# Re-pipelining of the QKV and attention phase: projection prologue, order of post-processing and attention, and PSUM bank layout of the scores

A Trainium2 kernel in Tile, reviewed for correctness before it was run.

## The reference

~~~python
import jax, jax.numpy as jnp
from jax import lax
import numpy as np
D_MODEL = 1024
BATCH = 1
SEQ = 1024
DEPTH = 1
EPS = 1e-6
POOL_WINDOWS = (2, 4, 8, 16)
N_POOL_GROUPS = len(POOL_WINDOWS)
POOL_WIDTH = D_MODEL // 2
POOL_GC = POOL_WIDTH // N_POOL_GROUPS
HEAD_DIM = 64
N_Q_HEADS = (D_MODEL // 2) // HEAD_DIM
N_KV_HEADS = 2
GROUP = N_Q_HEADS // N_KV_HEADS
ATTN_WIDTH = N_Q_HEADS * HEAD_DIM
KV_WIDTH = N_KV_HEADS * HEAD_DIM
WINDOW = 128
BLOCK = 128
NEG_INF = -1e30
ROPE_THETA = 500000.0
ROT_DIM = HEAD_DIM // 4
N_BRANCHES = 2
GATE_WIDTH = N_BRANCHES * D_MODEL
IN_SPLITS = (POOL_WIDTH, POOL_WIDTH + ATTN_WIDTH, POOL_WIDTH + ATTN_WIDTH + KV_WIDTH,
             POOL_WIDTH + ATTN_WIDTH + 2 * KV_WIDTH)
IN_WIDTH = POOL_WIDTH + ATTN_WIDTH + 2 * KV_WIDTH + GATE_WIDTH
D_FF = 4 * D_MODEL
kernel_name = "hybrid_pool_swa_sink_gated_block"
def _rmsnorm(x, g):
    xf = x.astype(jnp.float32)
    r = lax.rsqrt(jnp.mean(xf * xf, axis=-1, keepdims=True) + EPS)
    return (xf * r * g.astype(jnp.float32)).astype(x.dtype)
def _partial_rotary(t, cos, sin):
    half = ROT_DIM // 2
    t1 = t[..., :half]
    t2 = t[..., half:ROT_DIM]
    c = cos[None, :, None, :].astype(t.dtype)
    s = sin[None, :, None, :].astype(t.dtype)
    return jnp.concatenate([t1 * c - t2 * s, t2 * c + t1 * s, t[..., ROT_DIM:]], axis=-1)
def _multiscale_pool(u, w_pool, pool_scale):
    B, S, _ = u.shape
    uf = u.astype(jnp.float32)
    cs = jnp.pad(jnp.cumsum(uf, axis=1), ((0, 0), (1, 0), (0, 0)))
    t = jnp.arange(S)
    pooled = []
    for gi, w in enumerate(POOL_WINDOWS):
        c = cs[..., gi * POOL_GC:(gi + 1) * POOL_GC]
        upper = c[:, 1:]
        lower = jnp.pad(c[:, :S + 1 - w], ((0, 0), (w - 1, 0), (0, 0)))
        count = jnp.minimum(t + 1, w).astype(jnp.float32)[None, :, None]
        pooled.append((upper - lower) / count)
    pooled = jnp.stack(pooled, axis=2)
    diff = (pooled - uf.reshape(B, S, N_POOL_GROUPS, POOL_GC)).astype(u.dtype)
    mixed = jnp.einsum('bsgc,gcd->bsgd', diff, w_pool)
    return mixed.reshape(B, S, POOL_WIDTH) * pool_scale
def _sliding_window_sink_attention(q, k, v, sinks):
    B, S = q.shape[0], q.shape[1]
    nb = S // BLOCK
    qb = q.reshape(B, nb, BLOCK, N_KV_HEADS, GROUP, HEAD_DIM)
    def with_prev(t):
        tb = t.reshape(B, nb, BLOCK, N_KV_HEADS, HEAD_DIM)
        prev = jnp.pad(tb[:, :-1], ((0, 0), (1, 0), (0, 0), (0, 0), (0, 0)))
        return jnp.concatenate([prev, tb], axis=2)
    kk = with_prev(k)
    vv = with_prev(v)
    scale = HEAD_DIM ** -0.5
    s = jnp.einsum('bnqhgd,bnkhd->bnhgqk', qb, kk).astype(jnp.float32) * scale
    qi = jnp.arange(BLOCK)[:, None]
    kj = jnp.arange(2 * BLOCK)[None, :]
    rel = qi + BLOCK - kj
    band = (rel >= 0) & (rel < WINDOW)
    has_prev = (jnp.arange(nb) > 0)[:, None, None] | (kj >= BLOCK)[None]
    valid = band[None] & has_prev
    s = jnp.where(valid[None, :, None, None], s, NEG_INF)
    sink = jnp.broadcast_to(sinks.astype(jnp.float32).reshape(1, 1, N_KV_HEADS, GROUP, 1, 1),
                            s.shape[:-1] + (1,))
    p = jax.nn.softmax(jnp.concatenate([s, sink], axis=-1), axis=-1)[..., :-1]
    o = jnp.einsum('bnhgqk,bnkhd->bnqhgd', p.astype(v.dtype), vv)
    return o.reshape(B, S, ATTN_WIDTH)
def setup_inputs(seed: int = 0) -> dict:
    key = jax.random.key(seed)
    ks = jax.random.split(key, 16)
    nrm = jax.random.normal
    f32 = jnp.float32
    def gain(k):
        return 1.0 + 0.1 * nrm(k, (DEPTH, D_MODEL), f32)
    return {
        "x": nrm(ks[0], (BATCH, SEQ, D_MODEL), f32),
        "g_mix_pre": gain(ks[1]),
        "w_in": nrm(ks[2], (DEPTH, D_MODEL, IN_WIDTH), f32) * D_MODEL ** -0.5,
        "b_in": 0.02 * nrm(ks[3], (DEPTH, IN_WIDTH), f32),
        "w_pool": nrm(ks[4], (DEPTH, N_POOL_GROUPS, POOL_GC, POOL_GC), f32) * POOL_GC ** -0.5,
        "pool_scale": 1.0 + 0.1 * nrm(ks[5], (DEPTH, POOL_WIDTH), f32),
        "attn_sinks": 0.5 * nrm(ks[6], (DEPTH, N_Q_HEADS), f32),
        "w_branch_pool": nrm(ks[7], (DEPTH, POOL_WIDTH, D_MODEL), f32) * POOL_WIDTH ** -0.5,
        "w_branch_attn": nrm(ks[8], (DEPTH, ATTN_WIDTH, D_MODEL), f32) * ATTN_WIDTH ** -0.5,
        "w_out": nrm(ks[9], (DEPTH, D_MODEL, D_MODEL), f32) * D_MODEL ** -0.5,
        "g_mix_post": gain(ks[10]),
        "g_mlp_pre": gain(ks[11]),
        "w_up": nrm(ks[12], (DEPTH, D_MODEL, D_FF), f32) * D_MODEL ** -0.5,
        "w_down": nrm(ks[13], (DEPTH, D_FF, D_MODEL), f32) * D_FF ** -0.5,
        "g_mlp_post": gain(ks[14]),
    }
def reference(x, g_mix_pre, w_in, b_in, w_pool, pool_scale, attn_sinks, w_branch_pool,
              w_branch_attn, w_out, g_mix_post, g_mlp_pre, w_up, w_down, g_mlp_post):
    B, S, _ = x.shape
    pos = jnp.arange(S, dtype=jnp.float32)
    inv_freq = ROPE_THETA ** (-jnp.arange(0, ROT_DIM, 2, dtype=jnp.float32) / ROT_DIM)
    ang = pos[:, None] * inv_freq[None, :]
    cos, sin = jnp.cos(ang), jnp.sin(ang)
    for l in range(DEPTH):
        h = _rmsnorm(x, g_mix_pre[l])
        proj = jnp.einsum('bsd,de->bse', h, w_in[l]) + b_in[l]
        u_pool, q, k, v, gates = jnp.split(proj, IN_SPLITS, axis=-1)
        y_pool = _multiscale_pool(u_pool, w_pool[l], pool_scale[l])
        q = _partial_rotary(q.reshape(B, S, N_Q_HEADS, HEAD_DIM), cos, sin)
        k = _partial_rotary(k.reshape(B, S, N_KV_HEADS, HEAD_DIM), cos, sin)
        v = v.reshape(B, S, N_KV_HEADS, HEAD_DIM)
        y_attn = _sliding_window_sink_attention(
            q.reshape(B, S, N_KV_HEADS, GROUP, HEAD_DIM), k, v, attn_sinks[l])
        g = jax.nn.sigmoid(gates.astype(jnp.float32)).astype(x.dtype)
        g_pool, g_attn = g[..., :D_MODEL], g[..., D_MODEL:]
        merged = (g_pool * jnp.einsum('bsc,cd->bsd', y_pool, w_branch_pool[l])
                  + g_attn * jnp.einsum('bsc,cd->bsd', y_attn, w_branch_attn[l]))
        mix = jnp.einsum('bsd,de->bse', merged, w_out[l])
        x = x + _rmsnorm(mix, g_mix_post[l])
        h2 = _rmsnorm(x, g_mlp_pre[l])
        ff = jnp.einsum('bsf,fd->bsd',
                        jnp.square(jax.nn.relu(jnp.einsum('bsd,df->bsf', h2, w_up[l]))), w_down[l])
        x = x + _rmsnorm(ff, g_mlp_post[l])
    return x
_drawn_inputs = setup_inputs
def setup_inputs(seed=0):
    import zlib
    import numpy as np
    out = dict(_drawn_inputs(seed))
    spreads = {}
    factors = {'b_in': 3.3, 'attn_sinks': 8.0}
    for name, (base, spread) in spreads.items():
        noise = np.random.default_rng([zlib.crc32(name.encode()), seed]).standard_normal(out[name].shape)
        drawn = base * np.exp(spread * noise) if base else spread * noise
        out[name] = __import__('jax').numpy.asarray(drawn.astype(out[name].dtype))
    for name, factor in factors.items():
        out[name] = (out[name] * factor).astype(out[name].dtype)
    return out
~~~

## The kernel before

This version deadlocked:

~~~text
DeadlockException: Deadlock detected!
Tile qt_91_513 (needed by I-514, InstTensorCopy from kernel.py::74) is waiting for a slot of tag 'qt' of pool 'ap' (bufs=2); all of that tag's slots are held by qt_81_471, qt_86_492.
Tile at_115_653 (needed by I-654, InstMatmult from kernel.py::198) is waiting for a slot of tag 'at' of pool 'ps' (bufs=4); all of that tag's slots are held by at_101_598, at_113_647, at_89_506, at_94_527.
Tile qkv_177_1110 (needed by I-1111, InstTensorScalarPtr from kernel.py::159) is waiting for a slot of tag 'qkv' of pool 'ap' (bufs=2); all of that tag's slots are held by qkv_125_752, qkv_151_931.
Tile mm_297_1781 (needed by I-1783, InstMatmult from kernel.py::271) is waiting for a slot of tag 'mm' of pool 'ps' (bufs=4); all of that tag's slots are held by mm_175_1060, mm_176_1061, mm_284_1699, mm_285_1700.
Tile wh_340_2041 (needed by I-2043, InstTensorCopy from kernel.py::74) is waiting for a slot of tag 'wh' of pool 'wp' (bufs=6); all of that tag's slots are held by wh_295_1777, wh_296_1778, wh_309_1862, wh_310_1863, wh_324_1950, wh_325_1951.
Tile st_351_2159 (needed by I-2160, InstDMACopy from kernel.py::263) is waiting for a slot of tag 'st' of pool 'st' (bufs=3); all of that tag's slots are held by st_279_1688, st_339_2039, st_345_2099.
If the tiles on a line above must be live at the same time, raise bufs= for their tag or give some of them another tag.
  line 557, in kernel: with tile.TileContext(nc) as tc:
~~~

~~~python
import numpy as np
from contextlib import ExitStack
import concourse.bass as bass
import concourse.tile as tile
from concourse import mybir
from concourse._compat import with_exitstack
F32 = mybir.dt.float32
F32R = mybir.dt.float32r
AF = mybir.ActivationFunctionType
ALU = mybir.AluOpType
AX = mybir.AxisListType
P = 128
S = 1024
D = 1024
NT = S // P
NK = D // P
EPS = 1e-6
NEG = -1e30
WINDOWS = (2, 4, 8, 16)
NH = 8
HD = 64
ROT = 16
THETA = 500000.0
F = 4096
NF = F // P
HEAD_ORDER = (0, 4, 1, 5, 2, 6, 3, 7)
C_ID = 0
C_MASK = C_ID + P
C_COS = C_MASK + 2 * P
C_SIN = C_COS + NT * 8
C_CNT = C_SIN + NT * 8
C_N = C_CNT + 16
V_G = 0
V_BU = V_G + 8
V_BG = V_BU + 4
V_PS = V_BG + 16
V_N = V_PS + 4
@with_exitstack
def block_kernel(ctx: ExitStack, tc, xt, x, consts, vecs, sinks, b_qkv, g_post, g_mlp, g_mlp_post,
                 w_qkv, w_u, w_g, w_pool, w_bp, w_ba, w_o, w_up, w_dn, x1_dram, out):
    nc = tc.nc
    act, dve, pool, pe = nc.scalar, nc.vector, nc.gpsimd, nc.tensor
    cp = ctx.enter_context(tc.tile_pool(name="cp", bufs=1))
    bcp = ctx.enter_context(tc.tile_pool(name="bcp", bufs=2))
    st = ctx.enter_context(tc.tile_pool(name="st", bufs=3))
    wp = ctx.enter_context(tc.tile_pool(name="wp", bufs=6))
    sp = ctx.enter_context(tc.tile_pool(name="sp", bufs=3))
    ps = ctx.enter_context(tc.tile_pool(name="ps", bufs=4, space=bass.MemoryType.PSUM))
    cnt = [0]
    def nm(s):
        cnt[0] += 1
        return f"{s}_{cnt[0]}"
    def stage(shape):
        return st.tile([P] + shape, F32, tag="st", name=nm("st"))
    def wslot(shape):
        return wp.tile([P] + shape, F32R, tag="wh", name=nm("wh"))
    yp_pool = tc.tile_pool(name="yy", bufs=4, side="right")
    yy = yp_pool.__enter__()
    ap_pool = tc.tile_pool(name="ap", bufs=1)
    ap_ = ap_pool.__enter__()
    def at(tag, bufs, shape, dt=F32):
        return ap_.tile([P] + shape, dt, tag=tag, name=nm(tag), bufs=bufs)
    def g32(shape):
        return gp.tile([P] + shape, F32, tag="g", name=nm("g"))
    def gr(shape):
        return gp.tile([P] + shape, F32R, tag="g", name=nm("gr"))
    def bank(tag, shape=None):
        return ps.tile([P] + (shape or [512]), F32, tag=tag, name=nm(tag))
    def small(n=8, tag="sm"):
        return sp.tile([P, n], F32, tag=tag, name=nm(tag))
    def f32(ap):
        return ap.bitcast(F32)
    def split(hi, lo, src):
        act.copy(hi, src)
        dve.tensor_tensor(lo, src, f32(hi), ALU.subtract)
    def rsqrt(out_r, ms, n):
        s = small()
        act.activation(s[:, :n], ms, AF.Sqrt)
        r = small()
        dve.reciprocal(r[:, :n], s[:, :n])
        t = small()
        dve.tensor_tensor(t[:, :n], r[:, :n], r[:, :n], ALU.mult)
        dve.tensor_tensor(t[:, :n], t[:, :n], ms, ALU.mult)
        dve.tensor_scalar(t[:, :n], t[:, :n], -0.5, 1.5, ALU.mult, ALU.add)
        dve.tensor_tensor(out_r, r[:, :n], t[:, :n], ALU.mult)
    cst = cp.tile([P, C_N], F32, name="cst")
    vec = cp.tile([P, V_N], F32, name="vec")
    snk = cp.tile([P, NH], F32, name="snk")
    nsnk = cp.tile([P, NH], F32, name="nsnk")
    ss = cp.tile([P, NT], F32, name="ss")
    r1 = cp.tile([P, NT], F32, name="r1")
    ident = cst[:, C_ID:C_ID + P]
    mask = cst[:, C_MASK:C_MASK + 2 * P]
    def bcast(src, n):
        t = bcp.tile([P, 1024], F32, tag="bc", name=nm("bc"))
        nc.sync.dma_start(t[:, :n], src.unsqueeze(0).broadcast_to([P, n]))
        return t
    xpool = tc.tile_pool(name="xp", bufs=16, side="right", reuse_waits="tile")
    xp = xpool.__enter__()
    xhi, xlo = [], []
    wq, wkv = [], []
    nc.sync.dma_start(vec, vecs)
    def mm_qkv(n, k, bq, bkv):
        q, kv = wq[k], wkv[k // 2]
        for xs, parts in ((xhi[k], (0, 1)), (xlo[k], (0,))):
            l = xs[:, n * P:(n + 1) * P]
            for h in parts:
                first = k == 0 and xs is xhi[k] and h == 0
                last = k == NK - 1 and xs is xlo[k]
                pe.matmul(bq, l, q[:, h, :], start=first, stop=last)
                pe.matmul(bkv[:, :256], l, kv[:, h, k % 2, :], start=first, stop=last)
    banks = [(bank("at" if n < 2 else "mm"), bank("at" if n < 2 else "mm")) for n in range(4)]
    for k in range(NK):
        xs = stage([S])
        nc.sync.dma_start(xs, xt[k])
        ws = stage([768])
        nc.sync.dma_start(ws, w_qkv[k])
        hi = xp.tile([P, S], F32R, tag="x", name=nm("xhi"))
        lo = xp.tile([P, S], F32R, tag="x", name=nm("xlo"))
        gk = vec[:, V_G + k:V_G + k + 1]
        q = wslot([2, 512]) if k < 6 else at("wq", 6, [2, 512], F32R)
        if k % 2 == 0:
            wkv.append(at("wq", 6, [2, 2, 256], F32R))
        kv = wkv[-1]
        act.activation(hi, xs, AF.Identity, scale=gk)
        dve.scalar_tensor_tensor(lo, xs, gk, f32(hi), ALU.mult, ALU.subtract)
        split(q[:, 0, :], q[:, 1, :], ws[:, :512])
        split(kv[:, 0, k % 2, :], kv[:, 1, k % 2, :], ws[:, 512:])
        xhi.append(hi)
        xlo.append(lo)
        wq.append(q)
        for n in range(4):
            mm_qkv(n, k, *banks[n])
    nc.sync.dma_start(cst, consts)
    nc.sync.dma_start(snk, sinks.unsqueeze(0).broadcast_to([P, NH]))
    bq_b = bcast(b_qkv, 768)
    dve.tensor_scalar(nsnk, snk, -1.0, None, ALU.mult)
    for half in range(2):
        for n in range(4 * half, 4 * half + 4):
            xs = stage([S])
            nc.sync.dma_start(xs, x[n])
            act.activation(xs, xs, AF.Square, accum_out=ss[:, n:n + 1])
        hs = slice(4 * half, 4 * half + 4)
        ms = small()
        dve.tensor_scalar(ms[:, :4], ss[:, hs], 1.0 / D, EPS, ALU.mult, ALU.add)
        rsqrt(r1[:, hs], ms[:, :4], 4)
    khi = at("khi", 1, [S], F32R)
    klo = at("klo", 1, [S], F32R)
    vall = at("v", 1, [NT, P])
    y = [[None, None], [None, None]]
    for th in range(2):
        for kh in range(2):
            y[th][kh] = yy.tile([P, 2, 512], F32, tag="y", name=nm("y"))
    qts = {}
    def post_qkv(n, bq, bkv):
        tf = at("qkv", 2, [1024])
        t = tf[:, :768].rearrange("p (h d) -> p h d", d=HD)
        rn = r1[:, n:n + 1]
        dve.scalar_tensor_tensor(tf[:, :512], bq, rn, bq_b[:, :512], ALU.mult, ALU.add)
        dve.scalar_tensor_tensor(tf[:, 512:768], bkv[:, :256], rn, bq_b[:, 512:768], ALU.mult, ALU.add)
        act.copy(vall[:, n, :], tf[:, 640:768])
        c = cst[:, C_COS + 8 * n:C_COS + 8 * n + 8].unsqueeze(1).unsqueeze(1).broadcast_to([P, 10, 2, 8])
        s = cst[:, C_SIN + 8 * n:C_SIN + 8 * n + 8].unsqueeze(1).unsqueeze(1).broadcast_to([P, 10, 2, 8])
        rot = t[:, :10, :ROT].rearrange("p h (a b) -> p h a b", a=2)
        a = tf[:, 768:928].rearrange("p (h a b) -> p h a b", a=2, b=8)
        b = sp.tile([P, 10, 2, 8], F32, tag="rb", name=nm("rb"), bufs=1)
        pool.tensor_tensor(a, rot, c, ALU.mult)
        pool.tensor_tensor(b, rot, s, ALU.mult)
        pool.tensor_tensor(rot[:, :, 0, :], a[:, :, 0, :], b[:, :, 1, :], ALU.subtract)
        pool.tensor_tensor(rot[:, :, 1, :], a[:, :, 1, :], b[:, :, 0, :], ALU.add)
        bt, bk = bank("at"), bank("at")
        for m in range(4):
            pe.transpose(bt[:, m * P:(m + 1) * P], tf[:, m * P:(m + 1) * P], ident)
        pe.transpose(bk[:, :P], tf[:, 512:640], ident)
        qt = at("qt", 2, [2, 512], F32R)
        split(qt[:, 0, :], qt[:, 1, :], bt)
        ks = slice(n * P, (n + 1) * P)
        split(khi[:, ks], klo[:, ks], bk[:, :P])
        qts[n] = qt
    def attention(n):
        qt = qts.pop(n)
        k0 = max(n - 1, 0) * P
        nkb = 2 if n else 1
        nk = nkb * P
        msk = mask[:, 2 * P - nk:].unsqueeze(1).broadcast_to([P, 2, nk])
        nmx, es, den = small(), small(), small()
        pvs = None
        for g in range(2):
            s4 = at("s4", 4, [4, 256])
            for i in range(2):
                m = 2 * g + i
                b = bank("at", [2, 256])
                for kv in range(2):
                    r = slice(kv * HD, (kv + 1) * HD)
                    qh = qt[r, 0, m * P:(m + 1) * P]
                    ql = qt[r, 1, m * P:(m + 1) * P]
                    o = b[:, kv, :nk]
                    pe.matmul(o, qh, khi[r, k0:k0 + nk], start=True, stop=False)
                    pe.matmul(o, qh, klo[r, k0:k0 + nk], start=False, stop=False)
                    pe.matmul(o, ql, khi[r, k0:k0 + nk], start=False, stop=True)
                dve.scalar_tensor_tensor(s4[:, 2 * i:2 * i + 2, :nk], b[:, :, :nk], HD ** -0.5, msk,
                                         ALU.mult, ALU.add)
            gs = slice(4 * g, 4 * g + 4)
            dve.reduce_max(nmx[:, gs], s4[:, :, :nk], AX.X, negate=True)
            dve.tensor_tensor(nmx[:, gs], nmx[:, gs], nsnk[:, gs], ALU.min)
            dve.tensor_tensor(es[:, gs], snk[:, gs], nmx[:, gs], ALU.add)
            act.activation(es[:, gs], es[:, gs], AF.Exp)
            for j in range(4):
                h = 4 * g + j
                act.activation(s4[:, j, :nk], s4[:, j, :nk], AF.Exp, bias=nmx[:, h:h + 1],
                               accum_out=den[:, h:h + 1])
            pt = at("pt", 2, [4, 2, P])
            for i in range(2):
                b = bank("at", [2, 2, P])
                for jj in range(2):
                    for kb in range(nkb):
                        pe.transpose(b[:, jj, kb, :], s4[:, 2 * i + jj, kb * P:(kb + 1) * P], ident)
                if i:
                    dve.tensor_copy(pt[:, 2:4, :nkb, :], b[:, :, :nkb, :])
                else:
                    act.copy(pt[:, 0:2, :nkb, :], b[:, :, :nkb, :])
            if g == 0:
                pvs = bank("at", [NH, HD])
            for j in range(4):
                h = 4 * g + j
                for kb in range(nkb):
                    vb = k0 // P + kb
                    pe.matmul(pvs[:, h, :], pt[:, j, kb, :], vall[:, vb, (h % 2) * HD:(h % 2 + 1) * HD],
                              start=kb == 0, stop=kb == nkb - 1)
        rec = small()
        dve.tensor_tensor(den, den, es, ALU.add)
        dve.reciprocal(rec, den)
        o = at("o", 1, [NH, HD])
        dve.tensor_tensor(o, pvs, rec.unsqueeze(2).broadcast_to([P, NH, HD]), ALU.mult)
        of = o.rearrange("p h d -> p (h d)")
        b = bank("at", [4, P])
        for m in range(4):
            pe.transpose(b[:, m, :], of[:, m * P:(m + 1) * P], ident)
        th, c = n // 4, (n % 4) * P
        for kh in range(2):
            act.copy(y[th][kh][:, :, c:c + P], b[:, 2 * kh:2 * kh + 2, :])
    for n in range(4):
        post_qkv(n, *banks[n])
    for n in range(4, 8):
        bb = (bank("mm"), bank("mm"))
        for k in range(NK):
            mm_qkv(n, k, *bb)
        post_qkv(n, *bb)
        attention(n - 4)
    for n in range(4, 8):
        attention(n)
    ap_pool.__exit__(None, None, None)
    gp = ctx.enter_context(tc.tile_pool(name="gp", bufs=20, reuse_waits="tile"))
    rb = bcp.tile([P, 1024], F32, tag="bc", name="rb_all")
    for th in range(2):
        b = bank("at")
        for i in range(4):
            n = 4 * th + i
            pe.matmul(b[:, i * P:(i + 1) * P], r1[:, n:n + 1].broadcast_to([P, P]), ident, start=True, stop=True)
        act.copy(rb[:, th * 512:(th + 1) * 512], b)
    def load_w(src, shape):
        ws = stage(shape)
        nc.sync.dma_start(ws, src)
        hi, lo = wslot(shape), wslot(shape)
        split(hi, lo, ws)
        return hi, lo
    def mm_fm(bs, whi, wlo, rhs, nk):
        for k in range(nk):
            for th in range(2):
                for hl in range(2):
                    pe.matmul(bs[th], whi[:, k, :], rhs(k, hl, th), start=k == 0 and hl == 0, stop=False)
            for th in range(2):
                pe.matmul(bs[th], wlo[:, k, :], rhs(k, 0, th), start=False, stop=k == nk - 1)
    def xr(k, hl, th):
        return (xhi, xlo)[hl][k][:, th * 512:(th + 1) * 512]
    wps = stage([4, P])
    nc.sync.dma_start(wps, w_pool)
    wpt = gr([2, 4, P])
    split(wpt[:, 0], wpt[:, 1], wps)
    yp = []
    for gi, w in enumerate(WINDOWS):
        whi, wlo = load_w(w_u[gi], [NK, P])
        bs = [bank("mm"), bank("mm")]
        mm_fm(bs, whi, wlo, xr, NK)
        u = g32([S])
        for th in range(2):
            sl = slice(th * 512, (th + 1) * 512)
            dve.tensor_tensor(u[:, sl], bs[th], rb[:, sl], ALU.mult)
        act.activation(u, u, AF.Identity, bias=vec[:, V_BU + gi:V_BU + gi + 1])
        src, step = u, 1
        while step < w:
            t = g32([S])
            pool.tensor_tensor(t[:, step:], src[:, step:], src[:, :S - step], ALU.add)
            act.copy(t[:, :step], src[:, :step])
            src, step = t, 2 * step
        d = g32([S])
        dve.scalar_tensor_tensor(d, src, 1.0 / w, u, ALU.mult, ALU.subtract)
        dve.tensor_tensor(d[:, :w - 1], src[:, :w - 1], cst[:, C_CNT:C_CNT + w - 1], ALU.mult)
        dve.tensor_tensor(d[:, :w - 1], d[:, :w - 1], u[:, :w - 1], ALU.subtract)
        dhi, dlo = gr([S]), gr([S])
        split(dhi, dlo, d)
        yt = g32([S])
        for th in range(2):
            sl = slice(th * 512, (th + 1) * 512)
            b = bank("at")
            pe.matmul(b, wpt[:, 0, gi, :], dhi[:, sl], start=True, stop=False)
            pe.matmul(b, wpt[:, 0, gi, :], dlo[:, sl], start=False, stop=False)
            pe.matmul(b, wpt[:, 1, gi, :], dhi[:, sl], start=False, stop=True)
            act.activation(yt[:, sl], b, AF.Identity, scale=vec[:, V_PS + gi:V_PS + gi + 1])
        yp.append(yt)
    gates = []
    for m in range(16):
        whi, wlo = load_w(w_g[m], [NK, P])
        bs = [bank("mm"), bank("mm")]
        mm_fm(bs, whi, wlo, xr, NK)
        z = g32([S])
        for th in range(2):
            sl = slice(th * 512, (th + 1) * 512)
            dve.tensor_tensor(z[:, sl], bs[th], rb[:, sl], ALU.mult)
        act.activation(z, z, AF.Sigmoid, bias=vec[:, V_BG + m:V_BG + m + 1])
        gates.append(z)
    xpool.__exit__(None, None, None)
    ypool_ = tc.tile_pool(name="yq", bufs=16, side="right", reuse_waits="tile")
    yq = ypool_.__enter__()
    ysp = []
    for kt in range(4):
        hi = yq.tile([P, S], F32R, tag="yq", name=nm("yphi"))
        lo = yq.tile([P, S], F32R, tag="yq", name=nm("yplo"))
        split(hi, lo, yp[kt])
        ysp.append((hi, lo))
    asp = [[None, None], [None, None]]
    for kh in range(2):
        for th in range(2):
            hi = yq.tile([P, 2, 512], F32R, tag="yq", name=nm("yahi"))
            lo = yq.tile([P, 2, 512], F32R, tag="yq", name=nm("yalo"))
            split(hi, lo, y[th][kh])
            asp[th][kh] = (hi, lo)
    for m in range(8):
        whi, wlo = load_w(w_bp[m], [4, P])
        bs = [bank("mm"), bank("mm")]
        mm_fm(bs, whi, wlo, lambda k, hl, th: ysp[k][hl][:, th * 512:(th + 1) * 512], 4)
        for th in range(2):
            sl = slice(th * 512, (th + 1) * 512)
            dve.tensor_tensor(gates[m][:, sl], gates[m][:, sl], bs[th], ALU.mult)
    mg = []
    for m in range(8):
        whi, wlo = load_w(w_ba[m], [4, P])
        bs = [bank("mm"), bank("mm")]
        mm_fm(bs, whi, wlo, lambda k, hl, th: asp[th][k // 2][hl][:, k % 2, :], 4)
        ga = gates[8 + m]
        for th in range(2):
            sl = slice(th * 512, (th + 1) * 512)
            dve.tensor_tensor(ga[:, sl], ga[:, sl], bs[th], ALU.mult)
        pool.tensor_tensor(ga, ga, gates[m], ALU.add)
        mt = []
        for th in range(2):
            t = gr([2, 512])
            split(t[:, 0, :], t[:, 1, :], ga[:, th * 512:(th + 1) * 512])
            mt.append(t)
        mg.append(mt)
    ypool_.__exit__(None, None, None)
    yp_pool.__exit__(None, None, None)
    opool = tc.tile_pool(name="wo", bufs=16, side="right", reuse_waits="tile")
    wo = opool.__enter__()
    gpost_b = bcast(g_post, D)
    gmlp_b = bcast(g_mlp, D)
    wos = []
    for k in range(NK):
        s_ = stage([D])
        nc.sync.dma_start(s_, w_o[k])
        hi = wo.tile([P, D], F32R, tag="wo", name=nm("wohi"))
        lo = wo.tile([P, D], F32R, tag="wo", name=nm("wolo"))
        split(hi, lo, s_)
        wos.append((hi, lo))
    def mean_sq(src_halves, junk_halves):
        a = small(2, "sq")
        for i in range(2):
            act.activation(junk_halves[i], src_halves[i], AF.Square, accum_out=a[:, i:i + 1])
        ms = small(1, "ms")
        dve.tensor_tensor(ms, a[:, 0:1], a[:, 1:2], ALU.add)
        dve.tensor_scalar(ms, ms, 1.0 / D, EPS, ALU.mult, ALU.add)
        r = small(1, "rr")
        rsqrt(r, ms, 1)
        return r
    def halves(t):
        return t[:, :512], t[:, 512:]
    h2 = [[None] * 4, [None] * 4]
    for th in range(2):
        hs = []
        for i in range(4):
            n = 4 * th + i
            bs = [bank("mm"), bank("mm")]
            for k in range(NK):
                for hl in range(2):
                    l = mg[k][th][:, hl, i * P:(i + 1) * P]
                    for whl in range(2 - hl):
                        for dj in range(2):
                            pe.matmul(bs[dj], l, wos[k][whl][:, dj * 512:(dj + 1) * 512],
                                      start=k == 0 and hl == 0 and whl == 0, stop=k == NK - 1 and hl == 1)
            xs = stage([D])
            nc.sync.dma_start(xs, x[n])
            t = wo.tile([P, D], F32, tag="x1", name=nm("x1"), bufs=4)
            r = mean_sq(bs, halves(t))
            for dj in range(2):
                sl = slice(dj * 512, (dj + 1) * 512)
                dve.scalar_tensor_tensor(t[:, sl], bs[dj], r, gpost_b[:, sl], ALU.mult, ALU.mult)
            dve.tensor_tensor(t, t, xs, ALU.add)
            nc.sync.dma_start(x1_dram[n], t)
            r = mean_sq(halves(t), halves(xs))
            dve.scalar_tensor_tensor(t, t, r, gmlp_b, ALU.mult, ALU.mult)
            hs.append(t)
        for kk in range(4):
            h2[th][kk] = (gr([2, 512]), gr([2, 512]))
            for ki in range(2):
                k = 2 * kk + ki
                b = bank("at", [4, P])
                for i in range(4):
                    pe.transpose(b[:, i, :], hs[i][:, k * P:(k + 1) * P], ident)
                hi, lo = h2[th][kk]
                split(hi[:, ki, :], lo[:, ki, :], b.rearrange("p a b -> p (a b)"))
    opool.__exit__(None, None, None)
    fpool = tc.tile_pool(name="fp", bufs=6, side="right", reuse_waits="tile")
    fp = fpool.__enter__()
    gfin_b = bcast(g_mlp_post, D)
    def h2r(k, hl, th):
        return h2[th][k // 2][hl][:, k % 2, :]
    def load_dn(f):
        s_ = stage([D])
        nc.sync.dma_start(s_, w_dn[f])
        hi = fp.tile([P, D], F32R, tag="wd", name=nm("wdhi"), bufs=8)
        lo = fp.tile([P, D], F32R, tag="wd", name=nm("wdlo"), bufs=8)
        split(hi, lo, s_)
        return hi, lo
    def up_mm(f):
        whi, wlo = load_w(w_up[f], [NK, P])
        bs = [bank("mm"), bank("mm")]
        mm_fm(bs, whi, wlo, h2r, NK)
        return bs
    def up_post(bs):
        t = fp.tile([P, S], F32, tag="ft", name=nm("ft"), bufs=2)
        for th in range(2):
            sl = slice(th * 512, (th + 1) * 512)
            act.activation(t[:, sl], bs[th], AF.Relu)
        act.activation(t, t, AF.Square)
        hi = fp.tile([P, S], F32R, tag="f", name=nm("fhi"), bufs=6)
        lo = fp.tile([P, S], F32R, tag="f", name=nm("flo"), bufs=6)
        split(hi, lo, t)
        return hi, lo
    def up(f):
        return up_post(up_mm(f))
    def up_first(nf):
        ws = [load_w(w_up[f], [NK, P]) for f in range(nf)]
        bs = [[bank("mm"), bank("mm")] for _ in range(nf)]
        for th in range(2):
            for f in range(nf):
                for k in range(NK):
                    for whl in range(2):
                        for hl in range(2 - whl):
                            pe.matmul(bs[f][th], ws[f][whl][:, k, :], h2r(k, hl, th),
                                      start=k == 0 and whl == 0 and hl == 0, stop=k == NK - 1 and whl == 1)
        return {f: up_post(bs[f]) for f in range(nf)}
    CH = 2
    acc = [None] * NT
    def finish(n):
        xs = stage([D])
        nc.sync.dma_start(xs, x1_dram[n])
        junk = g32([D])
        r = mean_sq(halves(acc[n]), halves(junk))
        for dj in range(2):
            sl = slice(dj * 512, (dj + 1) * 512)
            dve.scalar_tensor_tensor(junk[:, sl], acc[n][:, sl], r, gfin_b[:, sl], ALU.mult, ALU.mult)
            dve.tensor_tensor(junk[:, sl], junk[:, sl], xs[:, sl], ALU.add)
            nc.sync.dma_start(out[n][:, sl], junk[:, sl])
    fs = up_first(2)
    for c in range(NF // CH):
        if c < NF // CH - 1:
            fs[2 * c + 2] = up(2 * c + 2)
        wd = [load_dn(CH * c + j) for j in range(CH)]
        for n in range(NT):
            bs = [bank("at"), bank("at")]
            for j in range(CH):
                for hl in range(2):
                    l = fs[CH * c + j][hl][:, n * P:(n + 1) * P]
                    for whl in range(2 - hl):
                        for dj in range(2):
                            pe.matmul(bs[dj], l, wd[j][whl][:, dj * 512:(dj + 1) * 512],
                                      start=j == 0 and hl == 0 and whl == 0, stop=j == CH - 1 and hl == 1)
            if c == 0:
                acc[n] = g32([D]) if n < 4 else fp.tile([P, D], F32, tag="acc", name=nm("acc"), bufs=4)
            for dj in range(2):
                sl = slice(dj * 512, (dj + 1) * 512)
                if c == 0:
                    dve.tensor_copy(acc[n][:, sl], bs[dj])
                else:
                    dve.tensor_tensor(acc[n][:, sl], acc[n][:, sl], bs[dj], ALU.add)
            if c == NF // CH - 1:
                finish(n)
        if c < NF // CH - 1:
            fs[2 * c + 3] = up(2 * c + 3)
    fpool.__exit__(None, None, None)
def _layout(inputs):
    a = {k: np.asarray(v) for k, v in inputs.items()}
    f = np.float32
    c = np.ascontiguousarray
    w_in, b_in = a["w_in"][0], a["b_in"][0]
    q = w_in[:, 512:1024].reshape(D, NH, HD)[:, HEAD_ORDER, :].reshape(D, 512)
    bq = b_in[512:1024].reshape(NH, HD)[list(HEAD_ORDER)].reshape(512)
    def fm(w, nm_):
        kk = w.shape[0] // P
        return c(w.reshape(kk, P, nm_, P).transpose(2, 1, 0, 3))
    x = a["x"][0]
    consts = np.zeros((P, C_N), f)
    consts[:, C_ID:C_ID + P] = np.eye(P, dtype=f)
    rel = np.arange(P)[:, None] + P - np.arange(2 * P)[None, :]
    consts[:, C_MASK:C_MASK + 2 * P] = np.where((rel >= 0) & (rel < P), 0.0, NEG)
    inv = f(THETA) ** (-np.arange(0, ROT, 2, dtype=f) / f(ROT))
    ang = np.arange(S, dtype=f)[:, None] * inv[None, :].astype(f)
    for col, t in ((C_COS, np.cos(ang)), (C_SIN, np.sin(ang))):
        consts[:, col:col + NT * 8] = t.reshape(NT, P, 8).transpose(1, 0, 2).reshape(P, NT * 8)
    consts[:, C_CNT:C_CNT + 16] = (f(1.0) / np.arange(1, 17, dtype=f))[None, :]
    vecs = np.concatenate([
        a["g_mix_pre"][0].reshape(8, P).T,
        b_in[:512].reshape(4, P).T,
        b_in[1280:].reshape(16, P).T,
        a["pool_scale"][0].reshape(4, P).T,
    ], axis=1)
    return [
        ("xt", c(x.T).reshape(NK, P, S)),
        ("x", x.reshape(NT, P, D)),
        ("consts", consts),
        ("vecs", c(vecs)),
        ("sinks", c(a["attn_sinks"][0][list(HEAD_ORDER)])),
        ("b_qkv", c(np.concatenate([bq, b_in[1024:1280]]))),
        ("g_post", a["g_mix_post"][0]),
        ("g_mlp", a["g_mlp_pre"][0]),
        ("g_mlp_post", a["g_mlp_post"][0]),
        ("w_qkv", c(np.concatenate([q, w_in[:, 1024:1280]], axis=1)).reshape(NK, P, 768)),
        ("w_u", fm(w_in[:, :512], 4)),
        ("w_g", fm(w_in[:, 1280:], 16)),
        ("w_pool", c(a["w_pool"][0].transpose(1, 0, 2))),
        ("w_bp", fm(a["w_branch_pool"][0], 8)),
        ("w_ba", fm(a["w_branch_attn"][0].reshape(NH, HD, D)[list(HEAD_ORDER)].reshape(512, D), 8)),
        ("w_o", a["w_out"][0].reshape(NK, P, D)),
        ("w_up", fm(a["w_up"][0], NF)),
        ("w_dn", a["w_down"][0].reshape(NF, P, D)),
    ]
def kernel(**inputs):
    import concourse.bacc as bacc
    from concourse.bass_utils import run_bass_kernel_spmd
    nc = bacc.Bacc("TRN2", target_bir_lowering=False, num_devices=1)
    arrays, args = {}, []
    for name, arr in _layout(inputs):
        arrays[f"in_{name}_dram"] = np.ascontiguousarray(arr)
        args.append(nc.dram_tensor(f"in_{name}_dram", arr.shape, F32, kind="ExternalInput").ap())
    x1 = nc.dram_tensor("x1_dram", (NT, P, D), F32, kind="Internal").ap()
    out = nc.dram_tensor("out_0_dram", (NT, P, D), F32, kind="ExternalOutput").ap()
    with tile.TileContext(nc) as tc:
        block_kernel(tc, *args, x1, out)
    r = run_bass_kernel_spmd(nc, [arrays], core_ids=[0])
    return r.results[0]["out_0_dram"].reshape(1, S, D)
~~~

## The change

The change keeps at most two transposed query tiles alive. The prologue now accumulates three token blocks while weights stream in. Each loop trip then projects block n+3, runs attention on block n and post-processes block n+2, so projection matmuls fill the gaps in the softmax chain. Scores move from one bank per head pair to one bank per KV head, so the two 64-row halves of the PE array write different PSUM banks. The score evacuation uses a rearranged view of `s4` to keep the head order.

~~~diff
--- before.py
+++ after.py
@@ -108,9 +108,9 @@
                 first = k == 0 and xs is xhi[k] and h == 0
                 last = k == NK - 1 and xs is xlo[k]
                 pe.matmul(bq, l, q[:, h, :], start=first, stop=last)
                 pe.matmul(bkv[:, :256], l, kv[:, h, k % 2, :], start=first, stop=last)
-    banks = [(bank("at" if n < 2 else "mm"), bank("at" if n < 2 else "mm")) for n in range(4)]
+    banks = [(bank("mm" if n else "at"), bank("mm" if n else "at")) for n in range(3)]
     for k in range(NK):
         xs = stage([S])
         nc.sync.dma_start(xs, xt[k])
         ws = stage([768])
@@ -128,9 +128,9 @@
         split(kv[:, 0, k % 2, :], kv[:, 1, k % 2, :], ws[:, 512:])
         xhi.append(hi)
         xlo.append(lo)
         wq.append(q)
-        for n in range(4):
+        for n in range(3):
             mm_qkv(n, k, *banks[n])
     nc.sync.dma_start(cst, consts)
     nc.sync.dma_start(snk, sinks.unsqueeze(0).broadcast_to([P, NH]))
     bq_b = bcast(b_qkv, 768)
@@ -186,20 +186,22 @@
         nmx, es, den = small(), small(), small()
         pvs = None
         for g in range(2):
             s4 = at("s4", 4, [4, 256])
+            sb = [bank("at", [2, 256]) for _ in range(2)]
             for i in range(2):
                 m = 2 * g + i
-                b = bank("at", [2, 256])
                 for kv in range(2):
                     r = slice(kv * HD, (kv + 1) * HD)
                     qh = qt[r, 0, m * P:(m + 1) * P]
                     ql = qt[r, 1, m * P:(m + 1) * P]
-                    o = b[:, kv, :nk]
+                    o = sb[kv][:, i, :nk]
                     pe.matmul(o, qh, khi[r, k0:k0 + nk], start=True, stop=False)
                     pe.matmul(o, qh, klo[r, k0:k0 + nk], start=False, stop=False)
                     pe.matmul(o, ql, khi[r, k0:k0 + nk], start=False, stop=True)
-                dve.scalar_tensor_tensor(s4[:, 2 * i:2 * i + 2, :nk], b[:, :, :nk], HD ** -0.5, msk,
+            s4v = s4.rearrange("p (i v) k -> p v i k", v=2)
+            for kv in range(2):
+                dve.scalar_tensor_tensor(s4v[:, kv, :, :nk], sb[kv][:, :, :nk], HD ** -0.5, msk,
                                          ALU.mult, ALU.add)
             gs = slice(4 * g, 4 * g + 4)
             dve.reduce_max(nmx[:, gs], s4[:, :, :nk], AX.X, negate=True)
             dve.tensor_tensor(nmx[:, gs], nmx[:, gs], nsnk[:, gs], ALU.min)
@@ -238,18 +240,18 @@
             pe.transpose(b[:, m, :], of[:, m * P:(m + 1) * P], ident)
         th, c = n // 4, (n % 4) * P
         for kh in range(2):
             act.copy(y[th][kh][:, :, c:c + P], b[:, 2 * kh:2 * kh + 2, :])
-    for n in range(4):
-        post_qkv(n, *banks[n])
-    for n in range(4, 8):
-        bb = (bank("mm"), bank("mm"))
-        for k in range(NK):
-            mm_qkv(n, k, *bb)
-        post_qkv(n, *bb)
-        attention(n - 4)
-    for n in range(4, 8):
+    post_qkv(0, *banks[0])
+    post_qkv(1, *banks[1])
+    for n in range(NT):
+        if n + 3 < NT:
+            banks.append((bank("mm"), bank("mm")))
+            for k in range(NK):
+                mm_qkv(n + 3, k, *banks[n + 3])
         attention(n)
+        if n + 2 < NT:
+            post_qkv(n + 2, *banks[n + 2])
     ap_pool.__exit__(None, None, None)
     gp = ctx.enter_context(tc.tile_pool(name="gp", bufs=20, reuse_waits="tile"))
     rb = bcp.tile([P, 1024], F32, tag="bc", name="rb_all")
     for th in range(2):
~~~

## The check

The check is the build for the chip, then a run in the instruction-level simulator with its race detector on. The run must end, and the outputs must be finite and agree with the reference within bounds. The ways it can end:

A. it passes
B. a data race: two accesses to the same memory (SBUF, PSUM or DRAM) that nothing orders, a PSUM bank conflict among them
C. a semaphore race: a wait that different increments can meet, or an increment or clear that is not ordered with a wait and can change what the wait sees
D. deadlock or hang: instructions wait on each other for ever, whether the build finds the cycle, the simulator stops, or the run times out
E. NaN or inf turns up in an output or on the way
F. wrong values: finite, but they differ from the reference by more than the check allows
G. a read of memory that was never written or still holds another tile's data, or an access out of bounds
H. the build refuses the kernel: no space, an operand or instruction that the hardware rules do not allow, or a check of the builder such as low-precision accumulation
I. the chip stops the program with an error

## The review, before the run

**Slots of `qt` (2), the old deadlock.** Four `post_qkv` calls used to precede `attention(0)`, so four `qt` tiles were wanted at once. Now `post_qkv(0)` and `post_qkv(1)` fill two slots. In trip n, `attention(n)` is the last reader of `qt[n]`, and only then does `post_qkv(n + 2)` write a new one. Never more than two are live. `qts.pop(n)` always finds its key, since block n is posted in trip n-2.

**PSUM tag `mm` (4).** Blocks 1 and 2 hold all four in the prologue. Trip 0 allocates `banks[3]`, which needs `banks[1]` free; `post_qkv(1)` stands before the loop. Trip n allocates `banks[n+3]` after `post_qkv(n+1)` has read its pair in trip n-1. The live set is blocks n+2 and n+3, so 4. Appends give indices 3 to 7 in order, and the last post is block 7 in trip 5.

**PSUM tag `at` (4).** Block 0 holds two, and its `bt`, `bk` make four. Block 1's `bt`, `bk` need block 0's banks, which the two `scalar_tensor_tensor` reads release. In attention, group 0 writes two score banks, two transpose banks, then `pvs`. Group 1 has `pvs` plus two score banks, so the first transpose bank takes the fourth slot. The second takes a score bank already drained into `s4`. The final `b` comes after those. Apart from `pvs`, no holder waits for a later tile of the tag.

**Tag `sm` (3), the tightest.** `nmx`, `es` and `den` hold all three, and `rec` is a fourth. It is first written by `dve.reciprocal(rec, den)`. By then the last Exp has read `nmx`, and `den += es` has read `es`. The next block's `nmx` comes after `rec` in code order. Safe, with no slack.

**Other slots.** `qkv` (2), `o` (1), `pt` (2) and `s4` (4) each retire before the next claimant needs them. `wq` needs four kv tiles plus two q tiles, which is 6. `wh` holds q for k < 6, which is 6, freed after block 7's projection.

**Score layout.** `sb[kv][:, i, :nk]` holds head 2(2g+i)+kv. The view `"p (i v) k -> p v i k"` sends `s4v[:, kv, i]` to `s4[:, 2i+kv]`, so `h = 4 * g + j` still matches `snk`, `nmx`, `den` and `h % 2` in the PV matmul. All operands of the evacuation are [P, 2, nk]. For block 0, nk is 128, and only written columns are read.

**Accumulation bits and collisions.** The Trainium skill's PSUM page says a starting matmul clears written-bits over the whole bank but leaves data. In each `sb[kv]`, the three matmuls of i=0 finish before i=1 starts, so no open sum is lost. That page also warns against different row tiles writing one bank together; partitions 0–63 and 64–127 now use separate banks. Projection groups have one bank each.

**Order of data.** `attention(n)` reads `khi`, `klo` and `vall` for blocks n-1 and n, posted by trip n-2 or before the loop. Dependencies come from access history, and no manual semaphore is touched.

**SBUF space.** About 48 KB of fixed pools, 80 KB for `gp` and 80 KB on the right comes to roughly 212,300 bytes of about 212,800. This is tight, but the diff changes no SBUF pool, tag or size.

**Later phases.** `g` (20) peaks at four `yp` plus sixteen gates, then at sixteen `h2` plus four accumulators. `f` (6) is at most three hi/lo pairs. `bc` (2) rotates in order. `x1_dram` is written long before `finish` reads it, and DVE overwrites `t` only after the store has read it.

**Numerics.** Three-term hi/lo products, the sink in both max and denominator, and a finite -1e30 mask are unchanged.

**Least trust:** slot progress across `at`, `sm` and the reuse of `ap` space by `gp`. The previous version stopped in the build, so this version of the later phases has not been shown to run.

A 0.82, B 0.04, C 0.01, D 0.06, E 0.01, F 0.03, G 0.01, H 0.02, I 0.00.

Forecast: A.

## The result

The version passed the check.

## Why

**The old cycle, counted.** The earlier build decides most of this. Counting `nm` calls in the old code gives 76 names before the first `post_qkv`, and each `post_qkv` uses five. So `qt_81` and `qt_86` belong to blocks 0 and 1, and `qt_91` to block 2. The last readers of `qt_81` are the score matmuls of `attention(0)`, which the old code placed after `post_qkv(4)`.

The holders `at_89`, `at_94` and `at_101` are the `bt` banks of blocks 2, 3 and 4. Each waits to be split into a `qt`. `attention(0)` comes next and starts at name 104. Its `pvs` is `at_113`, and `at_115` is its first score bank of group 1.

In code order the banks stand first and `at_115` last. `at_115` waited for a bank, `at_89` waited for `qt_91` and the other two `bt` banks for `qt` tiles behind it, and `qt_91` waited for `attention(0)` to finish with `qt_81`. The `qkv_177` line lies behind this: its holders are blocks 5 and 6, whose transposes need `at` banks after `at_115`. The `mm` line names block 7's pair, `mm_175` and `mm_176`, among its holders. The `wh` and `st` lines are not traced here.

**What breaks it.** Only `post_qkv(0)` and `post_qkv(1)` precede the loop. In each trip `attention(n)` stands before `post_qkv(n + 2, *banks[n + 2])`. When a third `qt` is wanted, every reader of the oldest is already earlier in the code. Any `bt` that waits for it also comes after all of `attention(n)`'s banks. Three or more posts ahead of the first attention would again put at least one waiting `bt` bank in front of the scores.

**Tag `mm`.** Four slots hold blocks 1 and 2 in the prologue. `post_qkv(1)` drains block 1 before trip 0 writes `banks[3]`, and each later trip repeats that step. With `range(4)` and the new tag choice, the prologue would ask in code order for six `mm` banks open together across all `k`, with four slots; whether reordering of ready work would let that through is not run.

**Tag `at`.** Group 1 takes `pvs`, two score banks and one transpose bank, which fit the four slots. The next transpose bank reuses a score bank that the evacuation into `s4` has drained.

**Score banks.** Each `sb[kv]` receives three matmuls for i=0, then three for i=1. The start flag of i=1 clears bits only after the i=0 sum is complete. Interleaving the two groups would lose partial sums.

**Head order.** `s4.rearrange("p (i v) k -> p v i k", v=2)` sends `(kv, i)` to position 2i+kv. That is the position `nmx`, `snk` and `vall`'s `h % 2` expect. Storing `sb[kv]` at `s4[:, 2*kv:2*kv+2]` would pair heads with the wrong sinks and values, giving finite but wrong output.

**Not settled.** The old layout put both KV heads' scores in one bank and never reached the simulator, so whether that alone would have failed is not run. A version with the new order and the old banks is not run. Swapping `attention(n)` and `post_qkv(n + 2)` would hold only one `bt`; whether that still deadlocks is also not run.

## On a chip

The Trainium skill's PSUM page says that concurrent writes from different row tiles into one bank and quadrant raise a collision or give silently wrong sums; the code now puts the 0–63 and 64–127 row halves in separate banks, but no chip run is shown. Whether the chip rounds the `F32R` hi/lo split as the simulator does, and how much faster the new order is, rests on nothing shown.

## The review in hindsight

The forecast was right. The deciding step was the `qt` count: "In trip n, `attention(n)` is the last reader of `qt[n]`, and only then does `post_qkv(n + 2)` write a new one." The `mm` count, with `post_qkv(1)` placed before the loop, and the mapping of `s4v` to position 2i+kv closed the other two changed areas.

One gap is real. The review explained the old deadlock by `qt` alone: "so four `qt` tiles were wanted at once." It also counted four posts before `attention(0)`, where the old code has five, since `post_qkv(4)` precedes it too. Here, wanting more tiles than slots was by itself only a wait, since `attention(0)` could have released `qt_81`. It became a cycle because the `bt` banks of blocks 2, 3 and 4, together with `pvs`, filled the four `at` slots that `attention(0)` needed. The tile numbers in the printed message show this. Tracing it would have shown that the new order also removes the `at` half, and would have accounted for the `qkv` line, instead of leaving "slot progress across `at`" among the points of least trust.

## What to carry to other kernels

When a software pipeline is reordered, write down for each tag which tiles are live at each first write, and check that the last reader of the slot to be reused stands earlier in the code. Read a deadlock message as a cycle that may run through several tags: turn tile numbers into stages, and find the stage whose output buffer is full while it holds the buffer another stage needs. When a PSUM result is split over banks differently, check that each accumulation group closes before the next start in that bank, and that the evacuation view restores the order later code indexes.
